# A change to a kernel

A Trainium2 kernel in Tile. Each change is traced through the code before it is run; then its result is given, and at the end why.

## The inputs

From the reference program:

~~~python
D_MODEL = 2048
BATCH = 1
SEQ = 512
DEPTH = 1
D_MIX = D_MODEL
D_RNN = D_MIX // 2
RNN_BLOCKS = 16
RNN_BLOCK = D_RNN // RNN_BLOCKS
CONV_WIDTH = 4
LRU_C = 8.0
MLA_HEADS = 8
QK_NOPE = 128
QK_ROPE = 64
V_HEAD = 128
D_ATT = MLA_HEADS * V_HEAD
Q_LORA = 512
KV_LORA = 512
ROPE_THETA = 10000.0
Q_BLOCK = 128
EPS = 1e-6
IN_SPLITS = (D_RNN, D_RNN, Q_LORA, KV_LORA, QK_ROPE, D_ATT)
D_IN = D_RNN + D_RNN + Q_LORA + KV_LORA + QK_ROPE + D_ATT
ADA_SCALE = 0.5
kernel_name = "hymba_rglru_mla_adaln_layer"
_drawn_inputs = setup_inputs
def setup_inputs(seed: int = 0) -> dict:
    key = jax.random.key(seed)
    ks = jax.random.split(key, 24)
    f32 = jnp.float32
    nrm = lambda k, shape, s: jax.random.normal(k, shape, f32) * s
    gain = lambda k, n: 1.0 + 0.02 * jax.random.normal(k, (DEPTH, n), f32)
    x = jax.random.normal(ks[0], (BATCH, SEQ, D_MODEL), f32)
    c = jax.random.normal(ks[1], (BATCH, D_MODEL), f32)
    offsets = jax.random.randint(ks[2], (BATCH, 1), 0, 1024, dtype=jnp.int32)
    positions = offsets + jnp.arange(SEQ, dtype=jnp.int32)[None, :]
    u = jax.random.uniform(ks[3], (DEPTH, D_RNN), f32, 0.9, 0.999)
    sl = u ** (1.0 / LRU_C)
    lru_lambda = jnp.log(sl) - jnp.log1p(-sl)
    return {
        "x": x,
        "c": c,
        "positions": positions,
        "w_ada": nrm(ks[4], (DEPTH, D_MODEL, 3 * D_MODEL), ADA_SCALE * D_MODEL ** -0.5),
        "b_ada": nrm(ks[5], (DEPTH, 3 * D_MODEL), 0.01),
        "w_in": nrm(ks[6], (DEPTH, D_MODEL, D_IN), D_MODEL ** -0.5),
        "conv_w": nrm(ks[7], (DEPTH, CONV_WIDTH, D_RNN), CONV_WIDTH ** -0.5),
        "conv_b": nrm(ks[8], (DEPTH, D_RNN), 0.01),
        "w_rg_a": nrm(ks[9], (DEPTH, RNN_BLOCKS, RNN_BLOCK, RNN_BLOCK), RNN_BLOCK ** -0.5),
        "b_rg_a": nrm(ks[10], (DEPTH, D_RNN), 0.01),
        "w_rg_x": nrm(ks[11], (DEPTH, RNN_BLOCKS, RNN_BLOCK, RNN_BLOCK), RNN_BLOCK ** -0.5),
        "b_rg_x": nrm(ks[12], (DEPTH, D_RNN), 0.01),
        "lru_lambda": lru_lambda,
        "q_a_norm": gain(ks[13], Q_LORA),
        "w_uq": nrm(ks[14], (DEPTH, Q_LORA, MLA_HEADS * (QK_NOPE + QK_ROPE)), Q_LORA ** -0.5),
        "kv_a_norm": gain(ks[15], KV_LORA),
        "w_ukv": nrm(ks[16], (DEPTH, KV_LORA, MLA_HEADS * (QK_NOPE + V_HEAD)), KV_LORA ** -0.5),
        "q_norm_nope": gain(ks[17], QK_NOPE),
        "q_norm_rope": gain(ks[18], QK_ROPE),
        "k_norm_nope": gain(ks[19], QK_NOPE),
        "k_norm_rope": gain(ks[20], QK_ROPE),
        "w_out": nrm(ks[21], (DEPTH, D_MIX, D_MODEL), D_MIX ** -0.5),
    }
def setup_inputs(seed=0):
    import zlib
    import numpy as np
    out = dict(_drawn_inputs(seed))
    spreads = {}
    factors = {'b_ada': 5.21,
     'conv_b': 8.0,
     'b_rg_a': 200.0,
     'b_rg_x': 64.0,
     'q_a_norm': 8.0,
     'w_uq': 3.6,
     'kv_a_norm': 8.0,
     'q_norm_nope': 8.0,
     'q_norm_rope': 8.0,
     'k_norm_nope': 8.0,
     'k_norm_rope': 8.0}
    for name, (base, spread) in spreads.items():
        noise = np.random.default_rng([zlib.crc32(name.encode()), seed]).standard_normal(out[name].shape)
        drawn = base * np.exp(spread * noise) if base else spread * noise
        out[name] = __import__('jax').numpy.asarray(drawn.astype(out[name].dtype))
    for name, factor in factors.items():
        out[name] = (out[name] * factor).astype(out[name].dtype)
    return out
~~~

## The kernel

This version passes the check below. Parts that the changes do not touch are left out, as marked.

~~~python
import itertools
import math
from contextlib import ExitStack, nullcontext
import numpy as np
import concourse.bass as bass
import concourse.bacc as bacc
import concourse.tile as tile
from concourse import mybir
from concourse.bass_utils import run_bass_kernel_spmd
F32 = mybir.dt.float32
F32R = mybir.dt.float32r
BF16 = mybir.dt.bfloat16
I32 = mybir.dt.int32
AF = mybir.ActivationFunctionType
ALU = mybir.AluOpType
AX = mybir.AxisListType
P = 128
S = 512
D = 2048
NK = D // P
NT = S // P
CHUNKS = ((0, 2), (2, 2), (4, 5), (9, 7))
KRS = ((0, 4), (4, 5), (9, 7))
EPS = 1e-6
MLA_H = 8
WIDE = (3, 2, 2)
NARROW = (6, 3, 3)
NPRE = 1
NPOST = 2
NU = 24
NS = 8
NRB = 8
GROUP = (4, 2, 1, 1)
RSTEPS = {1: 4, 2: 5, 3: 6, 4: 12, 5: 14, 6: 14, 7: 15, 8: 15}
MORDER = tuple(range(8)) + tuple(range(20, 24)) + tuple(range(16, 20)) + tuple(range(8, 16)) + tuple(range(24, 32))
TK = (7, 10, 10, 10, 10)
GSTART = 20
XSTEPS = (36, 40)
P0 = 8
SETUP = (2, 6)
WARM = (6, 0)
SQ_V = (1, 3, 5, 7)
EV_V = (2, 5, 8, 17)
NACC = 6
GRATE = 1.1
BANKS = dict(u=(0, 1, 3), f=(2,), sc=(4, 5), tp=(6,), op=(6,), tq=(7,), oa=(2, 3, 0, 1, 7, 4, 5, 6))
QUOTA = (13, 6, 5, 6, 10)
MAGIC = 12582912.0
C_BADA, C_CW, C_CB, C_BA, C_BX, C_LAM, C_QA, C_KVA, NVEC = 0, 48, 80, 88, 96, 104, 112, 116, 120
R_QN, R_KN, R_QR, R_KR, R_IF, R_ID, R_MK, NROW = 0, 128, 256, 320, 384, 416, 544, 672
TWO_PI = 2.0 * math.pi
def _cut(v, q):
    return round(v / q) * q
P1C = _cut(TWO_PI, 2.0 ** -9)
P2C = _cut(TWO_PI - P1C, 2.0 ** -21)
P3C = TWO_PI - P1C - P2C
def _mod2pi(v):
    return v - round(v / TWO_PI) * TWO_PI
C20, C8 = _mod2pi(2.0 ** 20), _mod2pi(256.0)
C20H, C8H = _cut(C20, 2.0 ** -9), _cut(C8, 2.0 ** -9)
INV_FREQ = np.array([
# ... lines 62 to 70 left out
def body(ctx, nc, tc, a):
    V, G, A, PE, DMA = nc.vector, nc.gpsimd, nc.scalar, nc.tensor, nc.sync
    last_tab = [None]
    def act(out, in_, func, **kw):
        return A.activation(out=out, in_=in_, func=func, **kw)
    def tab(out, in_, func, **kw):
        if last_tab[0] is None:
            i = act(out, in_, func, **kw)
        else:
            with tc.issue_after(last_tab[0]):
                i = act(out, in_, func, **kw)
        last_tab[0] = i.ins if hasattr(i, "ins") else i
        return i
    def stt(out, in0, scalar, in1, op0, op1, **kw):
        return V.scalar_tensor_tensor(out=out, in0=in0, scalar=scalar, in1=in1, op0=op0, op1=op1, **kw)
    mark = [None]
    def behind():
        return tc.issue_after(mark[0]) if mark[0] is not None else nullcontext()
    def ins_of(i):
        return i.ins if hasattr(i, "ins") else i
    def ts(o, i, s1, s2, o0, o1=None):
        if s2 is None:
            return V.tensor_scalar(out=o, in0=i, scalar1=s1, scalar2=None, op0=o0)
        return V.tensor_scalar(out=o, in0=i, scalar1=s1, scalar2=s2, op0=o0, op1=o1)
    def tt(o, x, y, op):
        return V.tensor_tensor(out=o, in0=x, in1=y, op=op)
    def split(hi, lo, src):
        act(hi, src, AF.Copy)
        return tt(lo, src, hi.bitcast(F32), ALU.subtract)
    def mm(out, lhsT, rhs, start, stop, **kw):
        return PE.matmul(out=out, lhsT=lhsT, rhs=rhs, start=start, stop=stop, **kw)
    def mm3(out, wh, wl, xh, xl, start, stop, **kw):
        mm(out, wh, xh, start, False, **kw)
        mm(out, wh, xl, False, False, **kw)
        mm(out, wl, xh, False, stop, **kw)
    def cols(i):
        return slice(i * P, (i + 1) * P)
    def mm_hi(out, wh, c0, xs, start, **kw):
        for i, (xh, xl) in enumerate(xs):
            mm(out, wh[:, cols(c0 + i)], xh, start and i == 0, False, **kw)
            mm(out, wh[:, cols(c0 + i)], xl, False, False, **kw)
    def mm_lo(out, wl, c0, xs, stop, **kw):
        for i, (xh, _) in enumerate(xs):
            last = mm(out, wl[:, cols(c0 + i)], xh, False, stop and i == len(xs) - 1, **kw)
        return last
    def mm3s(out, wh, wl, xs, start, stop):
        mm_hi(out, wh, 0, xs, start)
        mm_lo(out, wl, 0, xs, stop)
    def run(gen):
        for _ in gen:
            pass
    ctx.enter_context(tc.manual_schedule(engines={mybir.EngineType.SP}))
    cst = ctx.enter_context(tc.tile_pool(name="cst", bufs=1))
    pj = ctx.enter_context(tc.tile_pool(name="pj", bufs=1))
    big = ctx.enter_context(tc.tile_pool(name="big", bufs=1))
    psp = ctx.enter_context(tc.tile_pool(name="psp", bufs=1, space=bass.MemoryType.PSUM))
    wctx = ExitStack()
    WT = ("wraw", "whi", "wlo")
    wpool = [[wctx.enter_context(tc.tile_pool(name=t, bufs=1)) for t in WT], 2 * S, WIDE]
    p1ctx = ExitStack()
    p1 = p1ctx.enter_context(tc.tile_pool(name="p1", bufs=1))
    cyc = {}
    def banks(**kinds):
        for kind, lst in kinds.items():
            cyc[kind] = itertools.cycle(lst)
    def bank(kind, name):
        return psp.tile([P, S], F32, tag=f"b{next(cyc[kind])}", name=name)
    banks(mm=(0, 1, 2, 3, 4, 5), aux=(6, 7))
    def pjt(n, dt=F32, name=None):
        return pj.tile([P, S], dt, tag=f"pj{n}", name=name or f"pj{n}")
    def bigt(n, name, dt=F32):
        return big.tile([P, 2, S], dt, tag=f"B{n}", name=name)
    raws = itertools.cycle((None, None, None, 16, 17))
    def wtile(tag, name, dt=F32R):
        pools, n, bufs = wpool
        i = WT.index(tag)
        return pools[i].tile([P, n], dt, tag=tag, name=name, bufs=bufs[i])
    def wraw():
        n = next(raws) if wpool[1] > S and extra_raw[0] else None
        return wtile("wraw", "wraw", F32) if n is None else bigt(n, "wraw").rearrange("p k s -> p (k s)")
    extra_raw = [True]
    wlast = [None]
    def wload(src, n, after=None):
        raw = wraw()
        DMA.dma_start(out=raw[:, :n], in_=src)
        hi, lo = wtile("whi", "whi"), wtile("wlo", "wlo")
        act(hi[:, :n], raw[:, :n], AF.Copy)
        with tc.issue_after(after) if after is not None else nullcontext():
            wlast[0] = ins_of(tt(lo[:, :n], raw[:, :n], hi[:, :n].bitcast(F32), ALU.subtract))
        return hi, lo
    NB = 18
    vec = cst.tile([P, NVEC], F32, name="vec")
    row = cst.tile([P, NROW], F32, name="row")
    pos_i = cst.tile([P, NT], I32, name="pos_i")
    ident = row[:, R_ID:R_ID + P]
    ones = cst.tile([P, P], F32, name="ones")
    mhalf = cst.tile([P, 8], F32, name="mhalf")
    mod = cst.tile([P, 48], F32, name="mod")
    modh = cst.tile([P, 48], F32, name="modh")
    rl = cst.tile([P, 2, 2, NT], F32, name="rl")
    qtab = cst.tile([P, 2, NT, 64], F32, name="qtab")
    ktab = pjt(33, F32, "ktab").rearrange("p (f i c) -> p f i c", f=2, i=NT)
    sp8 = cst.tile([P, 8], F32, name="sp8")
    nsp8 = cst.tile([P, 8], F32, name="nsp8")
    kst_h = cst.tile([P, S], F32R, name="kst_h")
    kst_l = cst.tile([P, S], F32R, name="kst_l")
    ccol = p1.tile([P, NK], F32, name="ccol")
    A.dma_start(out=ccol, in_=a["ccol"])
    c4i = bigt(6, "c4i").rearrange("p k s -> p (k s)")[0:4, :S + 4]
    A.dma_start(out=c4i, in_=a["c4i"])
    c4, id4 = c4i[:, :S], c4i[:, S:]
    V.memset(ones, 1.0)
    V.memset(mhalf, -0.5)
    def rsq(out, ss, scale, n):
        G.tensor_scalar(out=out, in0=ss, scalar1=scale, scalar2=EPS, op0=ALU.mult, op1=ALU.add)
        G.tensor_tensor(out=out, in0=out, in1=mhalf[:, :n], op=ALU.pow)
    cb = p1.tile([P, 4, S], F32, name="cb")
    ch, cl = (pjt(9 + i, F32R, f"c4{n}")[0:4] for i, n in enumerate("hl"))
    sel = pjt(11, F32R, "sel")[0:4].rearrange("p (q o) -> p q o", q=4)
    junk = p1.tile([P, S], BF16, name="junk")
    V.memset(junk, 1.0)
    banks(cps=(0, 1, 2, 3), mr=(4, 5), un=(6, 4, 5, 0, 1, 2, 3), aux=(7,))
    junk_ps = bank("aux", "junk_ps")
    pe_last = [None]
    def chain(f):
        with tc.issue_after(pe_last[0]) if pe_last[0] is not None else nullcontext():
            i = f()
        pe_last[0] = ins_of(i)
        return i
    def warm(n):
        for _ in range(n):
            chain(lambda: mm(junk_ps, junk[:, :P], junk, True, True))
    xt = {}
    xn = [0]
    def xslot(name):
        n = xn[0]
        xn[0] += 1
        return pjt((36, 37, 34, 35)[n % 4], F32, name)
    def xload(k, keep=False):
        xt[k] = pjt(34 + k, F32, f"x{k}") if keep else xslot(f"x{k}")
        DMA.dma_start(out=xt[k], in_=a["x"][k])
    ttr_last = [None]
    def ttr(t, cv, j, first, last):
        with behind():
            ttr_last[0] = V.tensor_tensor_reduce(
                out=t, in0=t, in1=cv, op0=ALU.mult, op1=ALU.add, scale=1.0,
                scalar=vec[:, C_BADA + j:C_BADA + j + 1] if first else modh[:, j:j + 1],
                accum_out=(mod if last else modh)[:, j:j + 1])
    def ada(j, parts=(4,)):
        t = p1.tile([P, 4, S], F32, tag="ada", name="ada", bufs=3)
        n0 = 0
        for w in parts:
            c = slice(n0, n0 + w)
            DMA.dma_start(out=t[:, c], in_=a["ada"][j][:, n0 * S:(n0 + w) * S].rearrange("p (k s) -> p k s", k=w))
            ttr(t[:, c], cb[:, c], j, n0 == 0, n0 + w == 4)
            n0 += w
            yield
    def setup_rope():
        t2 = bigt(NK - 1, "rt")
        rt = [t2[:, i] for i in range(2)]
        tmp = lambda nm: rt["abcde".index(nm) // 4][:, cols("abcde".index(nm) % 4)]
        posf = cst.tile([P, NT], F32, name="posf")
        V.tensor_copy(out=posf, in_=pos_i)
        ang, nn, n2, xx, kk = tmp("a"), tmp("b"), tmp("c"), tmp("d"), tmp("e")
        for i in range(NT):
            ts(ang[:, i * 32:(i + 1) * 32], row[:, R_IF:R_IF + 32], posf[:, i:i + 1], None, ALU.mult)
        def rnd(o, i, s):
            ts(o, i, s, MAGIC, ALU.mult, ALU.add)
            ts(o, o, -MAGIC, None, ALU.add)
        def fma(o, i, s, o2):
            stt(o, i, s, o2, ALU.mult, ALU.add)
# ... lines 242 to 257 left out
        for c in (P1C, P2C, P3C):
            fma(xx, kk, -c, xx)
        ts(xx, xx, 3.1415925, -3.1415925, ALU.min, ALU.max)
        sn, cs = nn, n2
        tab(sn, xx, AF.Sin)
        tab(cs, xx, AF.Sin, scale=0.5)
        tt(cs, cs, cs, ALU.mult)
        ts(cs, cs, -2.0, 1.0, ALU.mult, ALU.add)
        sm = (128 + 64) ** -0.5
        ts(row[:, R_QN:R_QN + P], row[:, R_QN:R_QN + P], sm, None, ALU.mult)
        ts(row[:, R_QR:R_QR + 64], row[:, R_QR:R_QR + 64], sm, None, ALU.mult)
        for t, g0 in ((qtab, R_QR), (ktab, R_KR)):
            for f, sc in enumerate((cs, sn)):
                for hf in range(2):
                    gv = row[:, g0 + 32 * hf:g0 + 32 * hf + 32].rearrange("p (o c) -> p o c", o=1)
                    tt(t[:, f, :, 32 * hf:32 * hf + 32], sc.rearrange("p (i c) -> p i c", i=NT),
                       gv.broadcast_to([P, NT, 32]), ALU.mult)
    def setup_sp():
        lam = vec[:, C_LAM:C_LAM + 8]
        tmp = lambda nm: cst.tile([P, 8], F32, name="sp" + nm)
        ab, s, y, y2, acc, rc = (tmp(x) for x in "abcdef")
        ts(rc, lam, -1.0, None, ALU.mult)
        tt(ab, lam, rc, ALU.max)
        tab(s, ab, AF.Sigmoid, scale=-1.0)
        ts(rc, s, -1.0, 2.0, ALU.mult, ALU.add)
        V.reciprocal(out=rc, in_=rc)
        tt(y, s, rc, ALU.mult)
        tt(y2, y, y, ALU.mult)
        V.memset(acc, 1.0 / 17.0)
        for kx in range(7, -1, -1):
            tt(acc, acc, y2, ALU.mult)
            ts(acc, acc, 1.0 / (2 * kx + 1), None, ALU.add)
        tt(acc, acc, y, ALU.mult)
        ts(rc, lam, -1.0, 0.0, ALU.mult, ALU.max)
        ts(rc, rc, 8.0, None, ALU.mult)
        stt(sp8, acc, 16.0, rc, ALU.mult, ALU.add)
        ts(nsp8, sp8, -1.0, None, ALU.mult)
    ss8 = p1.tile([P, 8], F32, name="ss8")
    sqj, sqv = (bigt(n, "sqj").rearrange("p k s -> p (k s)") for n in (15, 14))
    def xsq(n):
        i, j = n // 2, n % 2
        t = bigt((2, 3, 8, 9, 10, 11, 12, 13)[n], "xtok").rearrange("p k s -> p (k s)")
        DMA.dma_start(out=t, in_=a["xtok"][i][:, j * 1024:(j + 1) * 1024])
        s = ss8[:, j * 4 + i:j * 4 + i + 1]
        if n in SQ_V:
            with behind():
                V.tensor_tensor_reduce(out=sqv, in0=t, in1=t, op0=ALU.mult, op1=ALU.add, scale=1.0, scalar=0.0,
                                       accum_out=s)
        else:
            act(sqj, t, AF.Square, accum_out=s)
    hh, hl = {}, {}
    KT0 = CHUNKS[0][1]
    XR, GR, QC, KVC, GA, KR = 0, 8, 16, 20, 24, 32
    wu = [pjt(24 + i, F32, "wu") for i in range(NU // 4)]
    def wu_load(n):
        DMA.dma_start(out=wu[n], in_=a["winu"][n])
    m0 = [bigt(4 + q, "m0").rearrange("p k s -> p (k s)").rearrange("p (b f) -> p b f", b=8) for q in range(2)]
    for q in range(4):
        DMA.dma_start(out=m0[q // 2][:, 4 * (q % 2):4 * (q % 2) + 4], in_=a["ada0"][:, 4 * q:4 * q + 4])
    xt[0] = pjt(30, F32, "x0")
    DMA.dma_start(out=xt[0], in_=a["x"][0])
    wu_load(0)
    DMA.dma_start(out=vec, in_=a["vec"])
    wu_load(1)
    A.dma_start(out=ident, in_=a["row"][:, R_ID:R_ID + P])
    tab(ccol, ccol, AF.Silu)
    V.tensor_copy(out=sel, in_=id4.rearrange("p (q o) -> p q o", o=1).broadcast_to([4, 4, P]))
    tab(c4, c4, AF.Silu)
    V.tensor_copy(out=ch, in_=c4)
    tt(cl, c4, ch.bitcast(F32), ALU.subtract)
    tab(p1.tile([P, 1], F32, name="sqrt0"), ones[:, 0:1], AF.Sqrt)
    warm(WARM[0])
    mr_ps, m0_ps = bank("mr", "mr_ps"), bank("mr", "m0_ps")
    for b in range(NK):
        if b and b % 4 == 0:
            warm(WARM[1])
        chain(lambda: mm(mr_ps[0:1, 0:P], ccol[:, b:b + 1], m0[b // 8][:, b % 8], b == 0, b == NK - 1))
    mrow = pjt(12, F32, "mrow")[0:1, 0:P]
    V.tensor_copy(out=mrow, in_=mr_ps[0:1, 0:P])
    chain(lambda: mm(m0_ps[:, 0:1], mrow, ones[0:1, 0:1], True, True))
    ts(vec[:, 16:32], vec[:, 16:32], 1.0, None, ALU.add)
    tt(mod[:, 16:17], m0_ps[:, 0:1], vec[:, 16:17], ALU.add)
    xs0 = pjt(31, F32, "xs0")
    mark[0] = ins_of(ts(xs0, xt[0], mod[:, 16:17], None, ALU.mult))
    cps = [bank("cps", "cb_ps") for _ in range(4)]
    def spread(r):
        for q in range(4):
            chain(lambda: mm(cps[q], sel[:, q], r, r is ch, r is cl))
    def proj_raw(n):
        ps = bank("un", "pu")
        chain(lambda: mm(ps, wu[n // 4][:, cols(n % 4)], xs0, True, True))
        with behind():
            if n in EV_V:
                V.tensor_copy(out=slot[MORDER[n]], in_=ps)
            else:
                act(slot[MORDER[n]], ps, AF.Copy)
    slot = {m: pjt(m) for m in MORDER[:NU]}
    spread(ch)
    for n in range(NU - NRB):
        if n % 2 == 0 and n < 14:
            xsq(n // 2)
        if n in (2, 6, 10, 13):
            wu_load({2: 2, 6: 3, 10: 4, 13: 5}[n])
        proj_raw(n)
        if not n:
            spread(cl)
            with behind():
                for q in range(4):
                    if q % 2:
                        V.tensor_copy(out=cb[:, q], in_=cps[q])
                    else:
                        act(cb[:, q], cps[q], AF.Copy)
        if n == 13:
            xsq(7)
    shift0 = ada(0, (3, 1))
    vx, yx, tx, rx = (p1.tile([P, NT], F32, name=n) for n in ("vx", "yx", "tx", "rx"))
    tt(vx, ss8[:, 0:4], ss8[:, 4:8], ALU.add)
    ts(vx, vx, 1.0 / D, EPS, ALU.mult, ALU.add)
    V.reciprocal(out=tx, in_=vx)
    tab(yx, tx, AF.Sqrt)
    tt(tx, yx, yx, ALU.mult)
    stt(tx, tx, -0.5, vx, ALU.mult, ALU.mult)
    stt(rx, tx, 1.5, yx, ALU.add, ALU.mult)
    ix = p1.tile([P, NT], F32, name="ix")
    mark[0] = ins_of(tt(ix, vx, rx, ALU.mult))
    def spread_col(ps, col):
        for i in range(NT):
            chain(lambda: mm(ps[:, cols(i)], col[:, i:i + 1].broadcast_to([P, P]), ident, True, True))
    ib_ps = bank("aux", "ib_ps")
    spread_col(ib_ps, ix)
    run(shift0)
    ib = bigt(7, "ib")[:, 0]
    rb = p1.tile([P, S], F32, name="rb")
    for n in range(NU - NRB, NU):
        proj_raw(n)
    act(ib, ib_ps, AF.Copy)
    KZ = sum(CHUNKS[1])
    def make_h(k):
        if 0 < k < KT0:
            yield from ada(16 + k, (2, 2))
            yield from ada(k, (2, 2))
        x, sc, sh = xt[k], mod[:, 16 + k:17 + k], mod[:, k:k + 1]
        t = bigt(k, f"h{k}", F32R)
        hh[k], hl[k] = t[:, 0], t[:, 1]
        if k < KZ:
            if k:
                act(x, x, AF.Copy, scale=sc)
                stt(x, ib, sh, x, ALU.mult, ALU.add)
            else:
                stt(x, ib_ps, sh, xs0, ALU.mult, ALU.add)
            act(hh[k], x, AF.Copy)
            i = tt(hl[k], x, hh[k].bitcast(F32), ALU.subtract)
            if k < KT0:
                mark[0] = wlast[0] = ins_of(i)
        else:
            stt(x, x, sc, rb, ALU.mult, ALU.mult)
            act(hh[k], x, AF.Identity, bias=sh)
            stt(hl[k], x, sh, hh[k].bitcast(F32), ALU.add, ALU.subtract)
        yield
    rows = [f + k for k in range(KT0, NK) for f in (16, 0)]
    tiles, loaded, summed = [], [0], [0]
    def row_load():
        j = rows[loaded[0]]
        if j >= 16:
            xload(j - 16)
        tiles.append(p1.tile([P, 4, S], F32, tag="ada", name="ada", bufs=3))
        DMA.dma_start(out=tiles[-1], in_=a["ada"][j].rearrange("p (k s) -> p k s", k=4))
        loaded[0] += 1
    def row_sums(n, tie=None):
        while summed[0] < n:
            row_load()
            mark[0] = wlast[0] if tie is None else tie
            j = rows[summed[0]]
            ttr(tiles.pop(0), cb, j, True, True)
            summed[0] += 1
            if j < 16:
                run(make_h(j))
    NCH = len(CHUNKS)
    slot.update({m: pjt(m) for m in range(33) if m not in slot})
    def evac(ci, m, ps):
        if ci == 0:
            act(slot[m], ps, AF.Copy)
        else:
            tt(slot[m], ps, slot[m], ALU.add)
    def hs(ci):
        k0, kc = CHUNKS[ci]
        return [(hh[k], hl[k]) for k in range(k0, k0 + kc)]
    def kept(ci, m, p):
        if ci == 2:
            tt(p, slot[m], rb, ALU.mult)
        elif ci:
            act(p, slot[m], AF.Copy)
    def store(ci, m, p):
        n = MORDER.index(m)
        if ci == 2 and n < NU:
            act(slot[m], p, AF.Identity, bias=b0[:, n:n + 1])
        else:
            act(slot[m], p, AF.Copy)
    def proj_group(ci, ms, src, ks):
        kc = len(ks)
        xs = [(hh[k], hl[k]) for k in ks]
        ps = [bank("mm", "pp") for _ in ms]
        for m, p in zip(ms, ps):
            kept(ci, m, p)
        kw = dict(skip_group_check=ci > 0)
        wh, wl = wload(src, len(ms) * kc * P)
        for i, p in enumerate(ps):
            mm_hi(p, wh, i * kc, xs, not ci, **kw)
        for i, m in enumerate(ms):
            mm_lo(ps[i], wl, i * kc, xs, True, **kw)
            store(ci, m, ps[i])
    def proj_stream(ci, ms, src, ks, ahead):
        ps = [bank("mm", "pp") for _ in ms]
        for m, p in zip(ms, ps):
            kept(ci, m, p)
        kw = dict(skip_group_check=ci > 0)
        tail = [None]
        for j, k in enumerate(ks):
            tie = wlast[0]
            if not ci:
                ahead(k)
            x, end = [(hh[k], hl[k])], j == len(ks) - 1
            for n in range(len(ms) // 4):
                wh, wl = wload(src[j, n], 4 * P, None if k else mark[0])
                q = range(4 * n, 4 * n + 4)
                for i in q:
                    with tc.issue_after(tail[0]) if end and tail[0] is not None else nullcontext():
                        mm_hi(ps[i], wh, i % 4, x, not ci and j == 0, **kw)
                    if end:
                        tail[0] = ins_of(mm_lo(ps[i], wl, i % 4, x, True, **kw))
                        store(ci, ms[i], ps[i])
                if not end:
                    for i in q:
                        mm_lo(ps[i], wl, i % 4, x, False, **kw)
            if ci:
                ahead(k, tie)
    def proj_last(n, kind, parts):
        ps = bank(kind, "pp")
        kc = CHUNKS[LC][1]
        for k0, k1 in parts:
            wh, wl = wload(a[f"win{LC}"][n, :, k0 * P:k1 * P], (k1 - k0) * P)
            mm3s(ps, wh, wl, hs(LC)[k0:k1], k0 == 0, k1 == kc)
            if k1 == kc:
                evac(LC, MORDER[n], ps)
            yield
    def proj_kr(ci):
        k0, kc = KRS[ci]
        xs = [(hh[k], hl[k]) for k in range(k0, k0 + kc)]
        ps = bank("mm", "pk")
        raw = wraw()
        DMA.dma_start(out=raw[:, :kc * 64], in_=a[f"wkr{ci}"])
        hl_ = wtile("whi", "wkhl")
        w3 = hl_[:, :kc * P].rearrange("p (k h c) -> p k h c", k=kc, h=2)
        r3 = raw[:, :kc * 64].rearrange("p (k c) -> p k c", k=kc)
        act(w3[:, :, 0], r3, AF.Copy)
        tt(w3[:, :, 1], r3, w3[:, :, 0].bitcast(F32), ALU.subtract)
        if ci == 1:
            tt(slot[KR], slot[KR], rb, ALU.mult)
        for i, (h, l) in enumerate(xs):
            mm(ps, hl_[:, cols(i)], h, i == 0, False)
            mm(ps, hl_[:, cols(i)], l, False, i == kc - 1)
        evac(ci, KR, ps)
    NCH = len(CHUNKS)
    LC = NCH - 1
    def first_ahead(k):
        if k:
            xload(k)
            run(make_h(k))
    run(make_h(0))
    rb_ps, sh_ps = bank("un", "rb_ps"), bank("un", "sh_ps")
    spread_col(rb_ps, rx)
    act(rb, rb_ps, AF.Copy)
    chain(lambda: mm(sh_ps[:, 0:P], mod[:, 0:1].broadcast_to([P, P]), ident, True, True))
    shrow = p1.tile([P, P], F32, name="shrow")
    act(shrow, sh_ps[:, 0:P], AF.Copy)
    banks(mm=(0, 1, 2, 3, 4, 5, 6, 7))
    proj_stream(0, MORDER[NU:NU + NS], a["wins0"], (0, 1), first_ahead)
    row_sums(1)
    b0 = p1.tile([P, NU], F32, name="b0")
    row_sums(2)
    def bias0():
        for n0 in range(0, NU, 8):
            n1 = min(NU, n0 + 8)
            t = bigt(13 + n0 // 8, "w0t").rearrange("p k s -> p (k s)")
            DMA.dma_start(out=t[:, :(n1 - n0) * P], in_=a["w0t"][:, n0 * P:n1 * P])
            with behind():
                for n in range(n0, n1):
                    c = cols(n - n0)
                    V.tensor_tensor_reduce(out=t[:, c], in0=t[:, c], in1=shrow, op0=ALU.mult, op1=ALU.add,
                                           scale=1.0, scalar=0.0, accum_out=b0[:, n:n + 1])
            yield
    def ahead(k, tie):
        row_sums(RSTEPS[k], tie)
        if k >= 5:
            next(bias, None)
    bias = bias0()
    ks = tuple(range(1, sum(CHUNKS[1])))
    proj_stream(1, MORDER[:NS], a["wins1"], ks, ahead)
    steps = [(MORDER[NS + 2 * g:NS + 2 * g + 2], a["win1a"][g], ks) for g in range((NU - NS) // 2)]
    steps += [(MORDER[NU + 2 * g:NU + 2 * g + 2], a["win1"][g], ks[1:]) for g in range((32 - NU) // 2)]
    n0, n1 = summed[0], 12
    for g, st in enumerate(steps):
        proj_group(1, *st)
        row_sums(n0 + (n1 - n0) * (g + 1) // len(steps))
        if g == len(steps) // 2:
            proj_kr(0)
    DMA.dma_start(out=row[:, :R_ID], in_=a["row"][:, :R_ID])
    DMA.dma_start(out=row[:, R_MK:], in_=a["row"][:, R_MK:])
    DMA.dma_start(out=pos_i, in_=a["pos"])
    ks = tuple(range(CHUNKS[2][0], sum(CHUNKS[2])))
    proj_stream(2, MORDER[:NS], a["wins2"], ks, ahead)
    n0, n1 = summed[0], 2 * (NK - KT0)
    for g in range(32 - NS):
        if g == 12:
            proj_kr(1)
        if g == SETUP[0]:
            with tc.issue_after(wlast[0]):
                setup_sp()
        if g == SETUP[1]:
            with tc.issue_after(wlast[0]):
                setup_rope()
        proj_group(2, MORDER[NS + g:NS + g + 1], a["win2"][g], ks)
        if g < 31 - NS:
            row_sums(n0 + (n1 - n0) * (g + 1) // (31 - NS))
    p1ctx.close()
    extra_raw[0] = False
    rgctx = ExitStack()
    rg = rgctx.enter_context(tc.tile_pool(name="rg", bufs=1))
    LK0 = CHUNKS[-1][0]
    FREE = list(range(LK0)) + list(range(16, NB))
    kvt = [bigt(FREE[i], f"kvt{i}", F32R) for i in range(5)]
    XC = [FREE[5 + i] for i in range(4)]
    AL = [FREE[9 + i] for i in range(2)]
    xcn, aln = [0], [0]
    def half(tags, cnt, cache, name):
        n = cnt[0]
        cnt[0] += 1
        if n % 2 == 0:
            cache[0] = bigt(tags[(n // 2) % len(tags)], name)
        return cache[0][:, n % 2]
    xcc, alc = [None], [None]
    def tmp(name):
        return rg.tile([P, S], F32, tag="t", name=name, bufs=4)
    def rg_conv(m):
        w = lambda t: vec[:, C_CW + 8 * t + m:C_CW + 8 * t + m + 1]
        x = slot[XR + m]
        xc = half(XC, xcn, xcc, "xc")
        act(xc, x, AF.Identity, scale=w(3), bias=vec[:, C_CB + m:C_CB + m + 1])
        for s in (1, 2, 3):
            stt(xc[:, s:S], x[:, 0:S - s], w(3 - s), xc[:, s:S], ALU.mult, ALU.add)
        xs = rg.tile([P, 2, S], F32R, tag="xs", name="xs", bufs=2)
        xh, xl = xs[:, 0], xs[:, 1]
        split(xh, xl, xc)
        raw = rg.tile([P, 256], F32, tag="graw", name="graw", bufs=2)
        DMA.dma_start(out=raw, in_=a["wrg"][m])
        gh = rg.tile([P, 256], F32R, tag="gh", name="gh", bufs=2)
        gl = rg.tile([P, 256], F32R, tag="gl", name="gl", bufs=2)
        split(gh, gl, raw)
        pr = bank("aux", "pr")
        mm3(pr, gh[:, 0:P], gl[:, 0:P], xh, xl, True, True)
        pi = bank("aux", "pi")
        mm3(pi, gh[:, P:2 * P], gl[:, P:2 * P], xh, xl, True, True)
        tab(x, pr, AF.Sigmoid, bias=vec[:, C_BA + m:C_BA + m + 1])
        ig = tmp("ig")
# ... lines 622 to 624 left out
    def rg_decay(m):
        r = slot[XR + m]
        al = half(AL, aln, alc, "al")
        tab(al, r, AF.Exp, scale=nsp8[:, m:m + 1])
        tab(r, r, AF.Tanh, scale=sp8[:, m:m + 1])
        a2 = tmp("a2")
        act(a2, al, AF.Square)
        stt(r, a2, 1.0, r, ALU.add, ALU.mult)
        return al
    def rg_scan(m, xc, al):
        r = slot[XR + m]
        tt(xc, r, xc, ALU.mult)
        V.tensor_tensor_scan(out=r, data0=al, data1=xc, initial=0.0, op0=ALU.mult, op1=ALU.add)
    def lat_stat(sq0, j, src):
        if j == 0:
            act(sq0, src, AF.Square)
            return
        sq = tmp("lsq")
        act(sq, src, AF.Square)
        tt(sq0, sq0, sq, ALU.add)
        if j == 3:
            ps = bank("aux", "lps")
            for i in range(NT):
                mm(ps[:, i:i + 1], sq0[:, i * P:(i + 1) * P], ones[:, 0:1], True, True)
            return ps
    def lat_fin(ps, which):
        ss = cst.tile([P, NT], F32, name=f"ls{which}")
        V.tensor_copy(out=ss, in_=ps[:, 0:NT])
        rsq(rl[:, which, 0, :], ss, 1.0 / 512.0, NT)
        tt(rl[:, which, 1, :], rl[:, which, 0, :], rl[:, which, 0, :], ALU.mult)
    def lat_split(hi, lo, src, gcol):
        act(hi, src, AF.Copy, scale=vec[:, gcol:gcol + 1])
        stt(lo, src, vec[:, gcol:gcol + 1], hi.bitcast(F32), ALU.mult, ALU.subtract)
# ... lines 658 to 662 left out
    def latent(m, base, which, hi, lo, gcol, cache=[None]):
        j = m - base
        if j == 0:
            cache[0] = rg.tile([P, S], F32, tag="lacc", name="lacc")
        lps = lat_stat(cache[0], j, slot[m])
        if j:
            hi[j] = pjt(m - 1, F32R, f"lat{m}")
        lat_split(hi[j], lo[j], slot[m], gcol + j)
        if j == 3:
            lat_fin(lps, which)
    def do_kr():
# ... lines 674 to 684 left out
        sk = cst.tile([P, NT], F32, name="sk")
        V.tensor_reduce(out=sk, in_=q3, axis=AX.X, op=ALU.add)
# ... lines 687 to 689 left out
        A_ = ab[:, 0:256].rearrange("p (i c) -> p i c", i=NT)
        B_ = ab[:, 256:512].rearrange("p (i c) -> p i c", i=NT)
# ... lines 692 to 704 left out
    def fin_gr(m):
        yt = tmp("yt")
        tt(yt, slot[XR + m], slot[GR + m], ALU.mult)
        yh[m] = pjt(XR + m, F32R, f"yh{m}")
        yl[m] = pjt(GR + m, F32R, f"yl{m}")
        split(yh[m], yl[m], yt)
    banks(mm=(0, 1, 2, 3), aux=(4, 5, 6, 7))
# ... lines 712 to 749 left out
    wpool[:] = [[ctx.enter_context(tc.tile_pool(name=t + "n", bufs=1)) for t in WT], S, NARROW]
    p3ctx = ExitStack()
    p3 = p3ctx.enter_context(tc.tile_pool(name="p3", bufs=1))
    mask = p3.tile([P, S], F32, name="mask")
    V.memset(mask[:, :S - P], 0.0)
    act(mask[:, S - P:], row[:, R_MK:], AF.Copy)
    HT = FREE[5:]
    banks(**BANKS)
    KT, QT = HT[0:3], HT[3:6]
    grp = {}
    def produce(g):
# ... lines 761 to 763 left out
        qp = [p3.tile([P, S], F32R, tag=f"qp{(2 * g + d) % 3}", name="qp") for d in range(2)]
# ... lines 765 to 796 left out
        def nope(pb, u, which, grow, dst):
            kt = p3.tile([P, S], F32, tag="kt", name="kt", bufs=2)
            s = p3.tile([P, 4], F32, tag="hs", name="hs", bufs=2)
            for i in range(2):
                act(kt[:, i * 256:(i + 1) * 256], pb[i][:, 0:256], AF.Copy)
            for q in range(4):
                jk = p3.tile([P, P], BF16, tag="jk", name="jk")
# ... lines 804 to 823 left out
        def val(pb, u):
            for i in range(2):
                for d in range(2):
                    c0 = 256 + d * P
                    act(vt4[d][:, 2 * u + i], pb[i][:, c0:c0 + P], AF.Copy, scale=rl[:, 0, 0, 2 * u + i:2 * u + i + 1])
            yield
        def qrope(pb, u):
            if u == 0:
                qs.append(p3.tile([P, S], F32, tag="qs", name="qs"))
            for i in range(2):
                act(qs[0][:, cols(2 * u + i)], pb[i][:, 256:384], AF.Copy)
            yield
        qs = []
        def qpe():
            o = p3.tile([P, S], F32, tag="qb", name="qo")
            act(o, qs[0], AF.Square)
            s = p3.tile([P, 8], F32, tag="hs8", name="hs8")
# ... lines 841 to 849 left out
            B_ = p3.tile([P, S], F32, tag="qa", name="qB")
# ... lines 851 to 861 left out
            H = (slice(0, 64), slice(64, P))
# ... lines 863 to 866 left out
        def qfin(pb, u):
            fs = [qrope(pb, u), nope(pb, u, 1, R_QN, qT)]
            return fs + [qpe()] if u else fs
        yield from unit("wq", 384, qh, ql, qfin)
        yield from unit("wkv", 512, kvh, kvl, lambda pb, u: [nope(pb, u, 0, R_KN, kT), val(pb, u)])
    def attend(g):
        kT, qT, qp, vt4 = grp[g]
        for hd in range(2):
            h = 2 * g + hd
            PT = p3.tile([P, NT, S], F32, tag="PT", name="PT")
            def block(i):
# ... lines 878 to 885 left out
                nm = p3.tile([P, 1], F32, tag="nm", name="nm", bufs=4)
                sm = p3.tile([P, 1], F32, tag="sm", name="sm", bufs=4)
                V.tensor_tensor_reduce(out=sp[:, :n], in0=sp[:, :n], in1=mask[:, S - n:], op0=ALU.add, op1=ALU.min,
                                       scale=-1.0, scalar=3e38, accum_out=nm)
                pr = p3.tile([P, S], F32, tag="pr", name="pr", bufs=2)
# ... lines 891 to 900 left out
            def pv():
# ... lines 902 to 905 left out
                yt = p3.tile([P, S], F32, tag="yt", name="yt")
# ... lines 907 to 922 left out
    YS = [QC + 3, KVC + 3, KR, 33, 34, KVC, KVC + 1, KVC + 2]
    ops = {}
    HV = [slice(0, S // 2), slice(S // 2, S)]
# ... lines 926 to 933 left out
        wh, wl = wload(a["wout"][m][:, k0 * P:k1 * P], (k1 - k0) * P)
# ... lines 935 to 944 left out
    AT = list(range(LK0, 16))
    def load_c():
        for i in range(2):
            t = bigt(AT[5 + i], f"cbo{i}")
            DMA.dma_start(out=t, in_=a["c"][2 * i:2 * i + 2].rearrange("(o k) s -> o k s", o=1).broadcast_to([P, 2, S]))
            cb2.append(t)
# ... lines 951 to 953 left out
    ring.append(lambda: p3.tile([P, 2, S], F32, tag="ada3", name="ada"))
    gq, loaded, gated = [], [0], [0]
    def gload():
        j, hf = 32 + order[loaded[0] // 2], loaded[0] % 2
        t = ring[loaded[0] % len(ring)]()
        A.dma_start(out=t, in_=a["ada"][j][:, hf * 1024:(hf + 1) * 1024].rearrange("p (k s) -> p k s", k=2))
        gq.append(t)
        loaded[0] += 1
    def gate():
        j, hf = 32 + order[gated[0] // 2], gated[0] % 2
        ttr(gq.pop(0), cb2[hf], j, hf == 0, hf == 1)
        gated[0] += 1
    def gates(n):
        ready, freed = len(gq), gated[0]
        while loaded[0] < min(32, freed + len(ring)):
            gload()
        while ready and gated[0] < n:
            with tc.issue_after(wlast[0]):
                gate()
            ready -= 1
    XRT = FREE[0:5] + [KT[0], KT[1], QT[0]]
    xo, nload = {}, [0]
    def oload():
        n = nload[0]
        mp = order[2 * n] // 2
        nload[0] += 1
        xo[mp] = bigt(XRT[n], "xo")
        for d in range(2):
            DMA.dma_start(out=xo[mp][:, d], in_=a["x"][2 * mp + d])
    def paced():
        st = 0
        for n, _ in enumerate(fillers()):
            if n >= GSTART:
                gates(int(st * GRATE))
                st += 1
            if n in XSTEPS:
                oload()
            yield
# ... lines 992 to 1035 left out
    def advance():
        for g_ in list(pipe):
            try:
                next(g_)
            except StopIteration:
                pipe.remove(g_)
    fill = paced()
    done = [0]
    def ticks(prod, att, n, quota):
# ... lines 1045 to 1052 left out
        for s in range(n):
# ... lines 1054 to 1060 left out
            while done[0] < f0 + quota * (s + 1) // n:
                next(fill, None)
                done[0] += 1
    ticks(produce(0), None, TK[0], QUOTA[0])
    for g in range(4):
        ticks(produce(g + 1) if g < 3 else None, attend(g), TK[g + 1], QUOTA[g + 1])
    while pipe:
        advance()
        next(fill, None)
    run(fill)
    def ofin(m, ps):
        r = xo[m // 2][:, m % 2]
        for i, t in enumerate(HV if m == order[-1] else [slice(0, S)]):
            stt(r[:, t], (ps if m != order[-1] else ops[m, i])[:, t], mod[:, 32 + m:33 + m], r[:, t], ALU.mult, ALU.add)
            A.dma_start(out=a["out"][m][:, t], in_=r[:, t])
    for m in order[4 + NPRE:4 + NPRE + NPOST]:
        oproj(m, 8, 12, True, False)
        half.add(m)
    wh, wl = wload(a["wlast"], 4 * P)
    for n, m in enumerate(order):
        if n < 4:
            mm3(ops[m], wh[:, cols(n)], wl[:, cols(n)], yh[15], yl[15], False, True)
        ks = [] if n < 4 else [(15, 16)] if m in half3 else [(12, 16)] if m in half else [(8, 12), (12, 16)]
        if m not in acc and m not in half:
            ks = [(0, 4), (4, 8)] + ks
        while gated[0] < 2 * n + 2:
            gates(32)
        for k0, k1 in ks:
            gates(min(32, gated[0] + 1))
            oproj(m, k0, k1, k0 == 0 or (m in acc and k0 == 8), k1 == 16)
        if nload[0] < min(8, n // 2 + 2):
            oload()
# ... lines 1093 to 1098 left out
def _layout(x, c, positions, w_ada, b_ada, w_in, conv_w, conv_b, w_rg_a, b_rg_a, w_rg_x, b_rg_x, lru_lambda,
# ... lines 1100 to 1102 left out
    d = {}
    d["x"] = con(x[0].T).reshape(NK, P, S)
    d["xtok"] = con(x[0]).reshape(NT, P, D)
    d["c"] = con(c).reshape(4, S)
    d["c4i"] = np.concatenate([d["c"], np.eye(4, dtype=f)], axis=1)
    d["ccol"] = con(c.reshape(NK, P).T)
    d["ada0"] = con(w_ada[0].reshape(NK, P, 3, D)[:, :, 1, :P].transpose(1, 0, 2))
    d["pos"] = con(positions[0].reshape(NT, P).T)
    d["ada"] = con(w_ada[0].T).reshape(48, P, D)
    w = w_in[0]
    cols = np.concatenate([w[:, 0:2048], w[:, 2048:2560], w[:, 2560:3072], w[:, 3136:4160]], axis=1)
    c4 = cols.reshape(NK, P, 32, P)
    c4 = c4[:, :, list(MORDER)]
    def groups(k0, k1, n0, n1, G):
        t = c4[k0:k1, :, n0:n1].reshape(k1 - k0, P, (n1 - n0) // G, G, P)
        return con(t.transpose(2, 1, 3, 0, 4)).reshape((n1 - n0) // G, P, G * (k1 - k0) * P)
    def pieces(k0, k1, n0, n1):
        return con(c4[k0:k1, :, n0:n1].reshape(k1 - k0, P, (n1 - n0) // 4, 4 * P).transpose(0, 2, 1, 3))
    d["winu"] = pieces(0, 1, 0, NU)[0]
    d["w0t"] = con(c4[0, :, :NU].transpose(2, 1, 0)).reshape(P, NU * P)
    d["wins0"] = pieces(0, 2, NU, NU + NS)
    kn = sum(CHUNKS[1])
    d["wins1"] = pieces(1, kn, 0, NS)
    d["win1a"] = groups(1, kn, NS, NU, 2)
    d["win1"] = groups(2, kn, NU, 32, 2)
    k0, k1 = CHUNKS[2][0], sum(CHUNKS[2])
    d["wins2"] = pieces(k0, k1, 0, NS)
    d["win2"] = groups(k0, k1, NS, 32, 1)
    d["win3"] = groups(CHUNKS[3][0], NK, 0, 32, 1)
    kr4 = w[:, 3072:3136].reshape(NK, P, 64)
    for ci, (k0, kc) in enumerate(KRS):
        d[f"wkr{ci}"] = con(kr4[k0:k0 + kc].transpose(1, 0, 2)).reshape(P, kc * 64)
    g = np.zeros((8, P, 2, P), f)
    for m in range(8):
        for gi, wr in enumerate((w_rg_a[0], w_rg_x[0])):
            for b in range(2):
                g[m, b * 64:(b + 1) * 64, gi, b * 64:(b + 1) * 64] = wr[2 * m + b]
    d["wrg"] = g.reshape(8, P, 256)
    kv = w_ukv[0].reshape(4, P, 4, 2, 2, P)
    d["wkv"] = con(kv.transpose(2, 1, 0, 4, 3, 5)).reshape(4, P, 2048)
    uq = w_uq[0].reshape(4, P, 4, 2, 192).transpose(2, 1, 0, 3, 4)
    parts = [uq[..., 0:128].reshape(4, P, 4, 256), uq[..., 128:192].reshape(4, P, 4, 128)]
    d["wq"] = con(np.concatenate(parts, axis=-1)).reshape(4, P, 1536)
    d["wlast"] = con(w_out[0][15 * P:, NACC * P:(NACC + 4) * P])
    d["wout"] = con(w_out[0].reshape(16, P, 16, P).transpose(2, 1, 0, 3)).reshape(16, P, 2048)
    v = np.zeros((P, NVEC), f)
    v[:, 0:48] = b_ada[0].reshape(48, P).T
    v[:, C_CW:C_CW + 32] = conv_w[0].reshape(4, 8, P).transpose(2, 0, 1).reshape(P, 32)
    for col, arr in ((C_CB, conv_b), (C_BA, b_rg_a), (C_BX, b_rg_x), (C_LAM, lru_lambda)):
        v[:, col:col + 8] = arr[0].reshape(8, P).T
    for col, arr in ((C_QA, q_a_norm), (C_KVA, kv_a_norm)):
        v[:, col:col + 4] = arr[0].reshape(4, P).T
    d["vec"] = v
    r = np.zeros((P, NROW), f)
    for col, arr in ((R_QN, q_norm_nope), (R_KN, k_norm_nope), (R_QR, q_norm_rope), (R_KR, k_norm_rope)):
        r[:, col:col + arr.shape[1]] = arr[0][None, :]
    r[:, R_IF:R_IF + 32] = INV_FREQ[None, :]
    r[:, R_ID:R_ID + P] = np.eye(P, dtype=f)
    r[:, R_MK:R_MK + P] = np.triu(np.full((P, P), -1e30, f), 1)
    d["row"] = r
    return d
def kernel(**inputs):
    arrays = _layout(**{k: np.asarray(v) for k, v in inputs.items()})
    nc = bacc.Bacc("TRN2", target_bir_lowering=False, num_devices=1, dynamic_dma_scratch_size=1024)
    a = {k: nc.dram_tensor("in_" + k, v.shape, mybir.dt.from_np(v.dtype), kind="ExternalInput").ap()
         for k, v in arrays.items()}
    a["out"] = nc.dram_tensor("out", (16, P, S), F32, kind="ExternalOutput").ap()
    with tile.TileContext(nc, schedule_with_timeline_sim=True) as tc:
        with ExitStack() as ctx:
            body(ctx, nc, tc, a)
    r = run_bass_kernel_spmd(nc, [{"in_" + k: v for k, v in arrays.items()}], core_ids=[0])
    o = np.asarray(r.results[0]["out"]).reshape(D, S)
    return np.ascontiguousarray(o.T).reshape(1, S, D)
~~~

## The check

Each version is built for the chip and then run in the instruction-level simulator with its race detector on. The run must end, and the outputs must be finite and agree with the reference within bounds. A version can fail by a data race, a semaphore race, a deadlock, NaN or inf, wrong values, a read of memory that it has not written, or a refusal by the build. The simulator fills memory that was never written with NaN and refuses most reads of bytes that still belong to an earlier tile. Tile gives a tile its slot at its first write; tiles of one tag take their slots in the order in which the code first writes them, while other ready work may be reordered; a deadlock over slots is found when the kernel is built. The race detector takes semaphore waits and drains, with what follows from them, as order. Queue order serves between TensorE's matmuls and transposes, except in the row-tile case below; on another engine it does not order a compute instruction's write after an earlier compute instruction's read, whatever the distance. It also counts as data races, when nothing orders them, two engines on one PSUM bank and 32-partition quadrant, reads included; two matmuls from different row tiles of one tiling mode into one bank and quadrant; and two Pool instructions in which different Q7 cores both read or both write the same 16 partitions, the cores being counted from each operand's start partition. A wait on an engine's compute instruction covers its earlier compute instructions. Most reads of SBUF or PSUM bytes last written under another tensor's name are refused, padding included.

## Change 1, to the kernel above

~~~diff
--- before.py
+++ after.py
@@ -28,8 +28,10 @@
 NPRE = 1
 NPOST = 2
 NU = 24
+NF = 8
+PLAN = {0: "cqq", 1: "sq", 2: "wq", 4: "q", 6: "q", 8: "wq", 10: "q"}
 NS = 8
-NRB = 8
+NRB = 6
 GROUP = (4, 2, 1, 1)
 RSTEPS = {1: 4, 2: 5, 3: 6, 4: 12, 5: 14, 6: 14, 7: 15, 8: 15}
 MORDER = tuple(range(8)) + tuple(range(20, 24)) + tuple(range(16, 20)) + tuple(range(8, 16)) + tuple(range(24, 32))
@@ -38,7 +40,7 @@
 XSTEPS = (36, 40)
 P0 = 8
 SETUP = (2, 6)
-WARM = (6, 0)
+WARM = (8, 2)
 SQ_V = (1, 3, 5, 7)
 EV_V = (2, 5, 8, 17)
 NACC = 6
@@ -178,6 +180,7 @@
     A.dma_start(out=ccol, in_=a["ccol"])
     c4i = bigt(6, "c4i").rearrange("p k s -> p (k s)")[0:4, :S + 4]
     A.dma_start(out=c4i, in_=a["c4i"])
+    A.dma_start(out=vec, in_=a["vec"])
     c4, id4 = c4i[:, :S], c4i[:, S:]
     V.memset(ones, 1.0)
     V.memset(mhalf, -0.5)
@@ -308,67 +311,83 @@
     hh, hl = {}, {}
     KT0 = CHUNKS[0][1]
     XR, GR, QC, KVC, GA, KR = 0, 8, 16, 20, 24, 32
-    wu = [pjt(24 + i, F32, "wu") for i in range(NU // 4)]
+    wu = [pjt(24 + i, F32, "wu") for i in range(NF // 4)]
     def wu_load(n):
         DMA.dma_start(out=wu[n], in_=a["winu"][n])
-    m0 = [bigt(4 + q, "m0").rearrange("p k s -> p (k s)").rearrange("p (b f) -> p b f", b=8) for q in range(2)]
-    for q in range(4):
-        DMA.dma_start(out=m0[q // 2][:, 4 * (q % 2):4 * (q % 2) + 4], in_=a["ada0"][:, 4 * q:4 * q + 4])
+    m0 = p1.tile([P, 4, S], F32, tag="ada", name="m0", bufs=3).rearrange("p k s -> p (k s)")
+    m0 = m0.rearrange("p (b f) -> p b f", b=NK)
+    for q in range(2):
+        DMA.dma_start(out=m0[:, 8 * q:8 * q + 8], in_=a["ada0"][:, 8 * q:8 * q + 8])
     xt[0] = pjt(30, F32, "x0")
     DMA.dma_start(out=xt[0], in_=a["x"][0])
-    wu_load(0)
-    DMA.dma_start(out=vec, in_=a["vec"])
-    wu_load(1)
-    A.dma_start(out=ident, in_=a["row"][:, R_ID:R_ID + P])
+    for n in range(NF // 4):
+        wu_load(n)
     tab(ccol, ccol, AF.Silu)
     V.tensor_copy(out=sel, in_=id4.rearrange("p (q o) -> p q o", o=1).broadcast_to([4, 4, P]))
     tab(c4, c4, AF.Silu)
     V.tensor_copy(out=ch, in_=c4)
     tt(cl, c4, ch.bitcast(F32), ALU.subtract)
     tab(p1.tile([P, 1], F32, name="sqrt0"), ones[:, 0:1], AF.Sqrt)
+    ts(vec[:, 16:32], vec[:, 16:32], 1.0, None, ALU.add)
+    x0b = pjt(28, F32, "x0b")
+    act(x0b, xt[0], AF.Copy, scale=vec[:, 16:17])
     warm(WARM[0])
     mr_ps, m0_ps = bank("mr", "mr_ps"), bank("mr", "m0_ps")
+    cps = [bank("cps", "cb_ps") for _ in range(4)]
+    def spread(r, qs=range(4)):
+        for q in qs:
+            chain(lambda: mm(cps[q], sel[:, q], r, r is ch, r is cl))
     for b in range(NK):
-        if b and b % 4 == 0:
-            warm(WARM[1])
-        chain(lambda: mm(mr_ps[0:1, 0:P], ccol[:, b:b + 1], m0[b // 8][:, b % 8], b == 0, b == NK - 1))
+        if b == NK // 2:
+            spread(ch)
+        chain(lambda: mm(mr_ps[0:1, 0:P], ccol[:, b:b + 1], m0[:, b], b == 0, b == NK - 1))
     mrow = pjt(12, F32, "mrow")[0:1, 0:P]
     V.tensor_copy(out=mrow, in_=mr_ps[0:1, 0:P])
+    spread(cl, range(2))
     chain(lambda: mm(m0_ps[:, 0:1], mrow, ones[0:1, 0:1], True, True))
-    ts(vec[:, 16:32], vec[:, 16:32], 1.0, None, ALU.add)
-    tt(mod[:, 16:17], m0_ps[:, 0:1], vec[:, 16:17], ALU.add)
+    spread(cl, range(2, 4))
+    warm(WARM[1])
     xs0 = pjt(31, F32, "xs0")
-    mark[0] = ins_of(ts(xs0, xt[0], mod[:, 16:17], None, ALU.mult))
-    cps = [bank("cps", "cb_ps") for _ in range(4)]
-    def spread(r):
-        for q in range(4):
-            chain(lambda: mm(cps[q], sel[:, q], r, r is ch, r is cl))
+    mark[0] = ins_of(stt(xs0, xt[0], m0_ps[:, 0:1], x0b, ALU.mult, ALU.add))
+    xs0h, xs0l = pjt(26, F32R, "xs0h"), pjt(27, F32R, "xs0l")
+    slot = {m: pjt(m) for m in MORDER[:NU]}
+    wuw = []
+    def wuw_load(n):
+        wuw.append(wload(a["winv"][n], 8 * P))
     def proj_raw(n):
         ps = bank("un", "pu")
-        chain(lambda: mm(ps, wu[n // 4][:, cols(n % 4)], xs0, True, True))
+        if n < NF:
+            chain(lambda: mm(ps, wu[n // 4][:, cols(n % 4)], xs0, True, True))
+        else:
+            wh, wl = wuw[(n - NF) // 8]
+            c = cols((n - NF) % 8)
+            chain(lambda: mm(ps, wh[:, c], xs0h, True, False))
+            chain(lambda: mm(ps, wh[:, c], xs0l, False, False))
+            chain(lambda: mm(ps, wl[:, c], xs0h, False, True))
         with behind():
             if n in EV_V:
                 V.tensor_copy(out=slot[MORDER[n]], in_=ps)
             else:
                 act(slot[MORDER[n]], ps, AF.Copy)
-    slot = {m: pjt(m) for m in MORDER[:NU]}
-    spread(ch)
+    xsteps = iter(range(8))
     for n in range(NU - NRB):
-        if n % 2 == 0 and n < 14:
-            xsq(n // 2)
-        if n in (2, 6, 10, 13):
-            wu_load({2: 2, 6: 3, 10: 4, 13: 5}[n])
+        for what in PLAN.get(n, ()):
+            if what == "q":
+                xsq(next(xsteps))
+            elif what == "w":
+                wuw_load(len(wuw))
+            elif what == "c":
+                with behind():
+                    for q in range(4):
+                        if q % 2:
+                            V.tensor_copy(out=cb[:, q], in_=cps[q])
+                        else:
+                            act(cb[:, q], cps[q], AF.Copy)
+            else:
+                with behind():
+                    split(xs0h, xs0l, xs0)
         proj_raw(n)
-        if not n:
-            spread(cl)
-            with behind():
-                for q in range(4):
-                    if q % 2:
-                        V.tensor_copy(out=cb[:, q], in_=cps[q])
-                    else:
-                        act(cb[:, q], cps[q], AF.Copy)
-        if n == 13:
-            xsq(7)
+    DMA.dma_start(out=ident, in_=a["row"][:, R_ID:R_ID + P])
     shift0 = ada(0, (3, 1))
     vx, yx, tx, rx = (p1.tile([P, NT], F32, name=n) for n in ("vx", "yx", "tx", "rx"))
     tt(vx, ss8[:, 0:4], ss8[:, 4:8], ALU.add)
@@ -524,9 +543,7 @@
             xload(k)
             run(make_h(k))
     run(make_h(0))
-    rb_ps, sh_ps = bank("un", "rb_ps"), bank("un", "sh_ps")
-    spread_col(rb_ps, rx)
-    act(rb, rb_ps, AF.Copy)
+    sh_ps = bank("un", "sh_ps")
     chain(lambda: mm(sh_ps[:, 0:P], mod[:, 0:1].broadcast_to([P, P]), ident, True, True))
     shrow = p1.tile([P, P], F32, name="shrow")
     act(shrow, sh_ps[:, 0:P], AF.Copy)
@@ -535,6 +552,8 @@
     row_sums(1)
     b0 = p1.tile([P, NU], F32, name="b0")
     row_sums(2)
+    with behind():
+        V.reciprocal(out=rb, in_=ib)
     def bias0():
         for n0 in range(0, NU, 8):
             n1 = min(NU, n0 + 8)
@@ -1118,7 +1137,8 @@
         return con(t.transpose(2, 1, 3, 0, 4)).reshape((n1 - n0) // G, P, G * (k1 - k0) * P)
     def pieces(k0, k1, n0, n1):
         return con(c4[k0:k1, :, n0:n1].reshape(k1 - k0, P, (n1 - n0) // 4, 4 * P).transpose(0, 2, 1, 3))
-    d["winu"] = pieces(0, 1, 0, NU)[0]
+    d["winu"] = pieces(0, 1, 0, NF)[0]
+    d["winv"] = pieces(0, 1, NF, NU)[0].reshape(2, -1, P, 4 * P).transpose(0, 2, 1, 3).reshape(2, P, -1)
     d["w0t"] = con(c4[0, :, :NU].transpose(2, 1, 0)).reshape(P, NU * P)
     d["wins0"] = pieces(0, 2, NU, NU + NS)
     kn = sum(CHUNKS[1])
~~~

### Trace

1. Hunks in order.
 - Constants: `NF = 8`, `PLAN`, `NRB` 8 to 6, `WARM` (6,0) to (8,2).
 - `vec` is loaded on the Activation queue, early.
 - `wu` shrinks to two tiles (pj24, pj25). `m0` moves from tags B4/B5 to one tile of tag "ada". `ident` leaves the Activation queue.
 - New `x0b` (pj28), `xs0h` (pj26), `xs0l` (pj27). `spread` is split around the `mr_ps` chain (banks 0-3 against 4).
 - `xs0` comes from `m0_ps` directly, and the write of `mod[:, 16:17]` is gone.
 - `wuw_load` uses the wraw/whi/wlo pools. `proj_raw` takes three float32r matmuls for n of 8 and up.
 - The loop follows `PLAN`. `ident` is loaded on SP after the loop.
 - `rb_ps` is removed, and `rb` becomes `V.reciprocal(out=rb, in_=ib)` after `row_sums(2)`.
 - Layout: `winu` is shortened and `winv` is new.

2. `PLAN`. The "q" entries are n=0 two, then n=1, 2, 4, 6, 8, 10 one each: 8 in all, matching `iter(range(8))`, so no StopIteration and all eight columns of `ss8` are written. Keys run to 10, inside `range(18)`. "w" falls at n=2 and n=8. `proj_raw(8)` reads `wuw[(8-8)//8]` = wuw[0], `proj_raw(15)` wuw[0], `proj_raw(16)` and `proj_raw(23)` wuw[1]. Both exist before their first use. "s" at n=1 writes `xs0h`, `xs0l` before n=8 reads them. "c" at n=0 writes all four blocks of `cb`.

3. `winv` shape. `pieces(0, 1, 8, 24)[0]` is (4, 128, 512). The reshape gives (2, 2, 128, 512), the transpose (2, 128, 2, 512), the last reshape (2, 128, 1024). Row n, column block i holds output 8 + 8n + i, which is `cols((n - NF) % 8)`. `wload(a["winv"][n], 8 * P)` moves 1024 columns, and the wide tile has 2*S = 1024. `winu` is (2, 128, 512), read at n//4 of 0 and 1.

4. `m0`. [P,4,S] is 2048 columns, viewed as 16 by 128; `ada0` is (P, 16, P), loaded in halves 0-7 and 8-15. Its readers are the 16 matmuls of the `mr_ps` chain. Tag "ada" has 3 slots of the same shape, and m0 is its first tile. The next are ada(0), ada(17) and then ada(1), which waits for the m0 slot; that slot's last reader was emitted long before. Closed, with no extra bytes.

5. `xs0`. Does it still equal x0*(1 + b + m0)? `ts(vec[:, 16:32], ..., 1.0` now precedes `act(x0b, xt[0], AF.Copy, scale=vec[:, 16:17])`, so x0b = x0*(1+b). Then `stt(xs0, xt[0], m0_ps[:, 0:1], x0b, ALU.mult, ALU.add)` adds x0*m0. Same value. The pointer scalar lies in PSUM and both tensors lie in SBUF at partition 0. The Trainium skill says that a VectorE instruction may take at most one tensor input from PSUM and that pointer scalars do not count, so the operand is legal.

6. Is `mod[:, 16:17]` read anywhere, now that nobody writes it? `make_h(0)` forms `sc=mod[:, 16:17]` as a slice, but with k=0 it takes `stt(x, ib_ps, sh, xs0, ...)`, which leaves sc out. `rows` starts at k=2, `make_h(1)` writes column 17, and the later printed readers use columns 0 to 15 and 17 onward. No unwritten byte is read.

7. `cps` against the `mr_ps` group. At b=8 `spread(ch)` starts groups in banks 0-3 while bank 4 is accumulating. The clearing of has_written is per 2 KiB bank by the Trainium skill, so neither disturbs the other. `spread(cl, range(2))` and `spread(cl, range(2, 4))` close all four. `cl` is computed before `warm(WARM[0])`. Both halves of one bank use K=4 from partition 0, the same row tile. `m0_ps` takes bank 5 and the junk matmuls bank 7.

8. Bank reuse. "un" cycles 6,4,5,0,1,2,3. n=0 takes 6. n=1 takes 4 after the `mrow` copy has read `mr_ps`. n=2 takes 5 after the stt has read `m0_ps`. n=3..6 take 0-3 after the `cb` copies, which are emitted at n=0. n=23 takes 5, since 23 mod 7 is 2. `sh_ps`, the 25th, takes 0. `ib_ps` holds 7, which the first stream's last bank needs; its readers `act(ib, ib_ps...)` and make_h(0)'s stt come earlier in the code. No wait points forward.

9. pj tags. `slot` spans tags 0-23 in this phase; ch, cl, sel, mrow sit at 9, 10, 11, 12. `slot[9]` is first written at n=17, after all spreads. Tags 24-31 become slots only in the first stream, stored after `make_h(0)` and after the last `proj_raw`. The readers of x0b, xs0h, xs0l, xs0 and x0 all precede that. Each tag has one tile at a time, written in code order.

10. Could the extra `wload` calls deadlock? whi and wlo have 2 slots: wuw[0] and wuw[1] fill them. The third hi belongs to the first stream and waits for wuw[0], last read at n=15. wraw has 3 slots, so neither load waits. The `raws` cycle shifts by two, making the third and fourth calls of the phase None and B16. B16 and B17 go only to raw tiles in the printed lines until `FREE`, and a raw tile is read out by its own split at once. SP order up to `ident` has no blocked transfer: m0, x0, wu, the xtok tiles (B2, B3, B8-B13), winv. Releases depend only on earlier code.

11. `ident` late. Both follow `DMA.dma_start(out=ident, ...)` in the code, so the dependency is a data wait on the DMA. The part of `row` below R_ID is loaded later, as is the mask. No reader stands between the old place and the new.

12. float32r matmuls. `chain(... True, False)`, `False, False`, `False, True` form one group in one bank, giving wh*xh + wh*xl + wl*xh. The hi parts are rounded by `act(..., AF.Copy)` into F32R tiles and the lo parts are written by VectorE into F32R tiles. Both operands are of that dtype. Values stay within split precision.

13. `rb`. `ix = vx * rx`, with rx the refined reciprocal root, so ix is the root and its reciprocal is rx again. `ib` covers all 512 columns through four `spread_col` blocks and the copy `act(ib, ib_ps, AF.Copy)`. First reader of `rb`? `make_h` reads it only for k >= KZ = 4, which is row 6 of the sums; `kept` and `proj_kr` read it with ci 2 and 1, later still. `row_sums(2)` reaches only k=2, and the reciprocal stands right after it. `ib` lives in B7 until `make_h(7)`; its other late reader is `make_h(3)`, also earlier. Written first, under its own name.

14. Order edges. `behind()` around the reciprocal ties to the last `wload` subtraction, already emitted; around "s" and "c" it ties to the xs0 stt, emitted before. wuw's subtraction carries no edge. `chain` ties each TensorE instruction to the preceding one, so no cycle forms. `make_h(0)` still sets `wlast[0]` before the first stream, overwriting wuw's value.

15. `vec` on the Activation queue is awaited by `ts(vec[:, 16:32]...)` as data, and the increment happens once. The first-sum `ttr` for rows 17 to 31 reads the incremented columns as before.

16. The left-out lines (`_layout`'s header, `produce`, `attend`, `fillers` and others) touch none of the new names in the printed parts. Weighing: no race, cycle, unwritten read or value change was found. The riskiest new accesses are the PSUM pointer scalar in the xs0 stt, closed by the pointer-scalar rule, and the late `rb`, closed by `row_sums(2)` stopping at k=2. The forecast is that the version passes.

Verdict before the run: it passes the check (chance of passing: 89 in 100).

### Result

The version passed the check.

## Why change 1 passed

A near version read memory that it had not written, or went out of bounds:

~~~text
RuntimeError: Attempt to read data for sbuf tensor rb_343 (id: 85) accessed memory that's uninitialized
~~~

From that version to this one:

~~~diff
--- before.py
+++ after.py
@@ -553,4 +553,6 @@
     b0 = p1.tile([P, NU], F32, name="b0")
     row_sums(2)
+    with behind():
+        V.reciprocal(out=rb, in_=ib)
     def bias0():
         for n0 in range(0, NU, 8):
@@ -575,7 +577,4 @@
     n0, n1 = summed[0], 12
     for g, st in enumerate(steps):
-        if g == 1:
-            with tc.issue_after(wlast[0]):
-                V.reciprocal(out=rb, in_=ib)
         proj_group(1, *st)
         row_sums(n0 + (n1 - n0) * (g + 1) // len(steps))
~~~

The place where it could most easily have broken is the new home of `rb`. Before the change, `act(rb, rb_ps, AF.Copy)` filled it ahead of the first stream. Now `V.reciprocal(out=rb, in_=ib)` is its only writer, so it must precede the first reader in code order. That reader is `stt(x, x, sc, rb, ALU.mult, ALU.mult)` in `make_h`, taken for k of `KZ` = 4 and up.

`rows` runs 18, 2, 19, 3, 20, 4, so k = 4 is the sixth sum. In the second stream `ks` is (1, 2, 3), and `ahead(3)` calls `row_sums(6)`, since `RSTEPS` gives 4, 5, 6. That stream therefore runs `make_h(4)` before the loop over `steps` begins.

The near version put the reciprocal inside that loop, at `g == 1`, after the reader. Its message names tensor `rb` as uninitialized; the reader is not named, but is likely `make_h(4)`. Here the line stands straight after `row_sums(2)`, which reaches only k = 2, and the source `ib` is already written by `act(ib, ib_ps, AF.Copy)`. The rule comes from the code's order and the check's message: a tile must be written before its first read.

The trace in hindsight. The forecast was right. Step 13 decided it: it placed the first reader of `rb` at the sixth row sum and the reciprocal after `row_sums(2)`. The near version's message confirms that the placing of this write was the live risk. The pass settles, for the simulator, the doubts over the PSUM pointer scalar in the `xs0` line, the bank reuse of steps 7 and 8, and the two extra `wload` calls of step 10. Whether the same holds on a chip is not run. Step 16 says that the left-out lines touch none of the new names, which the printed code cannot show; the pass shows no fault there.

To carry over. When the write of a shared tile moves later in a kernel, find its first reader by running the prefetch counters (here `RSTEPS` and `rows`) by hand, since a stream that prepares operands ahead may read the tile before the loop where it seems to be needed.
